# A change to a kernel

A Trainium2 kernel in Tile. Each change is traced through the code before it is run; then its result is given, and at the end why.

## The inputs

From the reference program:

~~~python
D_MODEL = 2048
BATCH = 1
SEQ = 256
DEPTH = 1
CHUNK = 64
PLE_DIM = 256
MIX_WIDTH = D_MODEL
SSM_WIDTH = MIX_WIDTH // 2
SSM_GROUP = 16
SSM_GROUPS = SSM_WIDTH // SSM_GROUP
SSM_STATE = 64
SB_WIDTH = MIX_WIDTH - SSM_WIDTH
SB_HEAD_DIM = 128
SB_HEADS = SB_WIDTH // SB_HEAD_DIM
Q_BLOCK = 128
D_FF = ((8 * D_MODEL // 3 + 255) // 256) * 256
EPS = 1e-6
DT_MIN = 1e-3
DT_MAX = 1e-1
LAMBDA_RE_MAX = -1e-4
kernel_name = "hybrid_s5_stickbreaking_macaron_layer"
_drawn_inputs = setup_inputs
def setup_inputs(seed: int = 0) -> dict:
    key = jax.random.key(seed)
    ks = iter(jax.random.split(key, 40))
    D, F = D_MODEL, D_FF
    G, H, P = SSM_GROUPS, SSM_GROUP, SSM_STATE
    def nrm(shape, scale):
        return scale * jax.random.normal(next(ks), shape, jnp.float32)
    def gain(n):
        return 1.0 + nrm((DEPTH, n), 0.02)
    n_idx = jnp.arange(P, dtype=jnp.float32)
    return {
        "x": nrm((BATCH, SEQ, D), 1.0),
        "p": nrm((DEPTH, BATCH, SEQ, PLE_DIM), 1.0),
        "ffn1_norm": gain(D),
        "ffn1_w_gate": nrm((DEPTH, D, F), D ** -0.5),
        "ffn1_w_up": nrm((DEPTH, D, F), D ** -0.5),
        "ffn1_w_down": nrm((DEPTH, F, D), F ** -0.5),
        "mix_norm": gain(D),
        "w_in": nrm((DEPTH, D, SSM_WIDTH + 3 * SB_WIDTH), D ** -0.5),
        "ssm_lambda_re": -0.5 + nrm((DEPTH, G, P), 0.01),
        "ssm_lambda_im": math.pi * jnp.broadcast_to(n_idx, (DEPTH, G, P)) + nrm((DEPTH, G, P), 0.01),
        "ssm_b_re": nrm((DEPTH, G, P, H), (2 * H) ** -0.5),
        "ssm_b_im": nrm((DEPTH, G, P, H), (2 * H) ** -0.5),
        "ssm_c_re": nrm((DEPTH, G, H, P), (2 * P) ** -0.5),
        "ssm_c_im": nrm((DEPTH, G, H, P), (2 * P) ** -0.5),
        "ssm_log_dt": jax.random.uniform(next(ks), (DEPTH, G), jnp.float32, math.log(DT_MIN), math.log(DT_MAX)),
        "ssm_d": nrm((DEPTH, SSM_WIDTH), 1.0),
        "ssm_w_glu": nrm((DEPTH, SSM_WIDTH, SSM_WIDTH), SSM_WIDTH ** -0.5),
        "ssm_b_glu": nrm((DEPTH, SSM_WIDTH), 0.01),
        "q_norm": gain(SB_HEAD_DIM),
        "k_norm": gain(SB_HEAD_DIM),
        "out_norm_ssm": gain(SSM_WIDTH),
        "out_norm_sb": gain(SB_WIDTH),
        "w_out": nrm((DEPTH, MIX_WIDTH, D), MIX_WIDTH ** -0.5),
        "ffn2_norm": gain(D),
        "ffn2_w_gate": nrm((DEPTH, D, F), D ** -0.5),
        "ffn2_w_up": nrm((DEPTH, D, F), D ** -0.5),
        "ffn2_w_down": nrm((DEPTH, F, D), F ** -0.5),
        "ple_norm": gain(D),
        "w_ple_gate": nrm((DEPTH, D, D), D ** -0.5),
        "w_ple_proj": nrm((DEPTH, PLE_DIM, D), PLE_DIM ** -0.5),
        "ple_post_norm": gain(D),
    }
def setup_inputs(seed=0):
    import zlib
    import numpy as np
    out = dict(_drawn_inputs(seed))
    spreads = {}
    factors = {'ffn1_norm': 7.188,
     'mix_norm': 4.053,
     'ssm_lambda_re': 200.0,
     'ssm_b_re': 3.282,
     'ssm_b_im': 3.354,
     'ssm_c_re': 3.289,
     'ssm_c_im': 3.296,
     'ssm_b_glu': 64.0,
     'q_norm': 8.0,
     'k_norm': 8.0,
     'out_norm_ssm': 58.72,
     'out_norm_sb': 51.536,
     'ffn2_norm': 24.95,
     'ple_norm': 64.0,
     'ple_post_norm': 200.0}
    for name, (base, spread) in spreads.items():
        noise = np.random.default_rng([zlib.crc32(name.encode()), seed]).standard_normal(out[name].shape)
        drawn = base * np.exp(spread * noise) if base else spread * noise
        out[name] = jnp.asarray(drawn.astype(out[name].dtype))
    for name, factor in factors.items():
        out[name] = (out[name] * factor).astype(out[name].dtype)
    return out
~~~

## The kernel

This version passes the check below. Parts that the changes do not touch are left out, as marked.

~~~python
import math
from contextlib import ExitStack, contextmanager
import concourse.bass as bass
import concourse.tile as tile
from concourse import mybir
from concourse._compat import with_exitstack
from concourse.masks import make_identity
F32 = mybir.dt.float32
F32R = mybir.dt.float32r
I32 = mybir.dt.int32
AF = mybir.ActivationFunctionType
ALU = mybir.AluOpType
AX = mybir.AxisListType
P = 128
# ... lines 15 to 23 left out
NB = 512
# ... lines 25 to 28 left out
def layer_kernel(ctx: ExitStack, tc: tile.TileContext, a: dict, shapes: dict, out: bass.AP):
    nc = tc.nc
    _, T, D = shapes["x"]
    F = shapes["ffn1_w_gate"][2]
    SW = shapes["ssm_d"][1]
# ... lines 34 to 38 left out
    TT = T // P
# ... lines 40 to 47 left out
    wp = ctx.enter_context(tc.tile_pool(name="wts", bufs=4))
    actp = ctx.enter_context(tc.tile_pool(name="act", bufs=1))
    comp = ctx.enter_context(tc.tile_pool(name="com", bufs=1))
    dramp = ctx.enter_context(tc.tile_pool(name="scratch", bufs=1, space=bass.MemoryType.DRAM))
    accp = ctx.enter_context(tc.tile_pool(name="acc", bufs=4, space=bass.MemoryType.PSUM))
    auxp = ctx.enter_context(tc.tile_pool(name="aux", bufs=2, space=bass.MemoryType.PSUM))
    count = [0]
    def uid(s):
        count[0] += 1
        return f"{s}_{count[0]}"
    def get(pool, tag, width=1024, bufs=1):
        return pool.tile([P, width], F32, tag=tag, name=uid(tag), bufs=bufs)
    def com(tag):
        return get(comp, tag, *{"sg": (1024, 1), "h": (1024, 2), "sq": (NB, 1), "mid": (2048, 1)}[tag])
    def phase(name):
        return tc.tile_pool(name=name, bufs=1, reuse_waits="tile")
    def aux(s="aux"):
        return auxp.tile([P, 1024], F32, tag="aux", name=uid(s))
    def acc(s="acc"):
        return accp.tile([P, NB], F32, tag="acc", name=uid(s))
    def small(n=8):
        return smp.tile([P, 8], F32, tag="sm", name=uid("sm"))[:, :n]
    def halves(kind):
        return [
            actp.tile([P, 4, T], F32R, tag=kind + s, name=uid(kind + s), bufs={"n": 4, "h": 2}[kind])
            for s in ("hi", "lo")
        ]
# ... lines 75 to 78 left out
    def step():
        for g in list(beside):
            if next(g, beside) is beside:
                beside.remove(g)
    def finish(g):
        for _ in g:
            pass
    def put_off(steps, fn, *args):
        def g():
            for _ in range(steps):
                yield
            fn(*args)
        return start(g())
# ... lines 92 to 101 left out
        nc.scalar.activation(tri_r, u, AF.Copy, scale=-1.0)
        nc.scalar.activation(late_r, u, AF.Copy, scale=-(2.0 ** 100))
        nc.scalar.copy(ident_r, ident)
        nc.scalar.activation(all_r, ones, AF.Copy, scale=-1.0)
    xt = [[], []]
    def place_x():
        for t in range(TT):
            x = wp.tile([P, ND, NB], F32, tag="raw", name=uid("x"), bufs=5)
            xt[t][:] = [x[:, n, :] for n in range(ND)]
    def fetch_x(rows):
        place_x()
        for n in range(ND):
            for t in range(TT):
                nc.gpsimd.dma_start(xt[t][n], rows[t * P : (t + 1) * P, n * NB : (n + 1) * NB])
# ... lines 116 to 120 left out
    def load_turned(n):
        turned = com("h" if n != 2 else "sg")
        (nc.scalar if n == 1 else nc.sync).dma_start(
            turned, a["turned"][:, NCOL + 4 * n * T : NCOL + (4 * n + 4) * T]
        )
        return turned
    widths = [KD] * 4 + [NH] * 4 + [1] * 2
    NCOL = sum(widths)
    gains = cpool.tile([P, NCOL + T], F32, name="gains")
    nc.scalar.dma_start(gains, a["turned"][:, : NCOL + T])
    def col(name, k, n=1):
        c0 = sum(widths[: COLUMNS.index(name)])
        return gains[:, c0 + k : c0 + k + n]
    def split(hi, lo, src, scale=None, pinned=False):
        if scale is None:
            copy = nc.scalar.copy(hi, src)
            if pinned:
                pin(copy)
            rest = nc.vector.tensor_tensor(out=lo, in0=src, in1=hi.bitcast(F32), op=ALU.subtract)
            return copy.ins, rest.ins
        else:
            split_each(hi.unsqueeze(1), lo.unsqueeze(1), src.unsqueeze(1), [scale])
    def split_each(hi, lo, src, scales):
        for j, scale in enumerate(scales):
            nc.scalar.activation(hi[:, j], src[:, j], AF.Copy, scale=scale)
        for j, scale in enumerate(scales):
            nc.vector.scalar_tensor_tensor(
                out=lo[:, j], in0=src[:, j], scalar=scale, in1=hi[:, j].bitcast(F32),
                op0=ALU.mult, op1=ALU.subtract,
# ... lines 150 to 162 left out
    def turn_blocks(mid, src, t, k0, nk):
        nc.vector.transpose(
            mid[:, :, t, k0 : k0 + nk, :].rearrange("p q f b -> p f q b"),
            src.rearrange("p (f q b) -> p f q b", f=nk, q=4),
        )
    def turn_quarters(out, mid, steps):
        def g():
            for _ in range(steps):
                yield
            for i in range(4):
                for q in range(4):
                    nc.sync.dma_start(
                        out[32 * q : 32 * q + 32].rearrange("p (t i w) -> p t i w", t=TT, i=4)[:, :, i],
                        mid[32 * i : 32 * i + 32, q].rearrange("p t f b -> p t (f b)"),
# ... lines 177 to 183 left out
    def warm_up(n):
        ps = aux()
        for _ in range(n):
            pin(nc.tensor.matmul(ps[:, :P], lhsT=ones, rhs=ones, start=True, stop=True))
    def quarter(w, kb, n0):
        return w[n0 // NB, kb].rearrange("p (j n) -> p j n", n=NB)
    def first_quarters(w, xn):
        rest = com("h")
        raws = [wp.tile([P, 4, NB], F32, tag="raw", name=uid("raw"), bufs=5) for _ in range(2)]
        src = [quarter(w, i, 0) for i in range(2)]
        for j in range(2):
            nc.sync.dma_start(raws[0][:, j, :], src[0][:, j, :])
        nc.scalar.dma_start(rest[:, : 3 * T], a["turned"][:, NCOL + T : NCOL + 4 * T])
        nc.sync.dma_start(raws[0][:, 2:, :], src[0][:, 2:, :])
        second = xn.laid(1)
        for j in range(0, 4, 2):
            nc.sync.dma_start(raws[1][:, j : j + 2, :], src[1][:, j : j + 2, :])
        part = halves("n")
        parts = [[wp.tile([P, 2, NB], F32R, tag=s, name=uid(s)) for s in ("whi", "wlo")] for _ in range(2)]
        for j in range(4):
            xj = rest[:, (j - 1) * T : j * T] if j else gains[:, NCOL:]
            xhi, xlo = (u[:, j, :] for u in part)
            whi, wlo = (u[:, j % 2, :] for u in parts[j // 2])
            gain = col(xn.gain, j)
            if j:
                pin(nc.scalar.activation(xhi, xj, AF.Copy, scale=gain))
            else:
                pin(nc.vector.tensor_scalar(xhi, xj, gain, None, op0=ALU.mult))
            pin(nc.scalar.copy(whi, raws[0][:, j, :]))
            pin(nc.vector.scalar_tensor_tensor(
                out=xlo, in0=xj, scalar=gain, in1=xhi.bitcast(F32), op0=ALU.mult, op1=ALU.subtract
            ))
            pin(nc.vector.tensor_tensor(out=wlo, in0=raws[0][:, j, :], in1=whi.bitcast(F32), op=ALU.subtract))
        xn.parts[0] = part
        xn.parted(1, second.rearrange("p (j s) -> p j s", j=4))
        return [(h, *parts[h]) for h in range(2)], weight_split(raws[1], 4)
    ring = [None, 0]
    def weight_pair():
        extra, i = ring
        ring[1] += 1
        pool, tags = (extra, ("shi", "slo")) if extra and i % 7 % 2 else (wp, ("whi", "wlo"))
        return [
            pool.tile([P, 2, NB], F32R, tag=s, name=uid(s), bufs=3 if pool is extra else None) for s in tags
        ]
    @contextmanager
    def sums_phase(name):
        with phase(name) as pool:
            yield pool
            ring[0] = None
    def weight_split(raw, nk, own=None):
        for h in range(nk // 2):
            if own:
                hi, lo = (own.tile([P, 2, NB], F32R, name=uid(s)) for s in ("whi", "wlo"))
            else:
                hi, lo = weight_pair()
            split(hi, lo, raw[:, 2 * h : 2 * h + 2, :])
            yield h, hi, lo
    def weight_halves(w, k0, nk, n0, own=None):
# ... lines 242 to 259 stand in the diff
            part = act(k0 // 4)
            quarter = first[k0 // 4] if k0 // 4 < len(first) else weight_halves(w, k0, min(4, nkt - k0), n0)
            for half in list(quarter):
                k = k0 + 2 * half[0]
                gemm_half(ps, (part, half), range(TT), k == 0, k + 2 == nkt)
                if first and half[0] == 0 and k0 + 4 < nkt:
                    act(k0 // 4 + 1)
                step()
        return ps
    def gemm_pair(act, ws, nkt):
        ps = [[acc(), acc()] for _ in ws]
        last = nkt // 4 - 1
        for ks in (range(last - 1), (last - 1,), (last,)):
            for (w, n0), banks in zip(ws, ps):
                for k in ks:
                    part = act(k)
                    for half in list(weight_halves(w, 4 * k, 4, n0)):
                        gemm_half(banks, (part, half), range(TT), k + half[0] == 0, k == last and half[0] == 1)
                        step()
                if last in ks:
                    yield banks
    def gemm_resident(act, w, n0, nkt, own, own_k, parts=1):
        halves = []
        for k0 in range(0, nkt, 4):
            part = act(k0 // 4)
            for half in weight_halves(w, k0, min(4, nkt - k0), n0, own=own if k0 < own_k else None):
                halves.append((part, half))
        for t in range(TT):
            n = parts if t == TT - 1 else 1
            for c in range(n):
                ps = acc()[:, : NB // n]
                for i, half in enumerate(halves):
                    gemm_half({t: ps}, half, (t,), i == 0, i == len(halves) - 1, slice(c * NB // n, (c + 1) * NB // n))
                yield ps
    class Normed:
        def __init__(self, gain, laid=None, kinds="nnnn", late=1):
            self.early = ND - late
            self.kinds = kinds
            self.gain = gain
            self.laid = laid
            self.parts = {}
            self.mid = None
            self.ss = [small(ND) for _ in range(TT)]
            self.r = None
        def block(self, n):
            if self.laid:
                ps = self.laid(n)
            elif n < self.early:
                if n % 2 == 0 or self.mid is None:
                    self.mid = com("mid")
                mid = self.mid[:, n % 2 * 1024 : n % 2 * 1024 + 1024].rearrange(
                    "p (q t f b) -> p q t f b", q=4, t=TT, b=32
                )
                out = com("h")
                for t in range(TT):
                    turn_blocks(mid, xt[t][n], t, 0, 4)
                soon = n >= ND - 2
                turn_quarters(out, mid, 4 if soon else 6)
                put_off(9 if soon else 11, self.parted, n, by_tile(out, 4))
                put_off(1, self.squares, n)
                return
            else:
                ps = aux()
                for t in range(TT):
                    for j in range(4):
                        pin(nc.tensor.transpose(
                            ps[:, j * T + t * P : j * T + (t + 1) * P], xt[t][n][:, j * P : (j + 1) * P], ident
                        ))
            self.parted(n, ps.rearrange("p (j s) -> p j s", j=4))
            if not self.laid:
                put_off(1, self.squares, n)
        def parted(self, n, turned):
            hi, lo = halves(self.kinds[n])
            views = (hi, lo) if len(turned.shape) == 3 else (in_32(u) for u in (hi, lo))
            split_each(*views, turned, [col(self.gain, 4 * n + j) for j in range(4)])
            self.parts[n] = (hi, lo)
        def squares(self, n):
            for t in range(TT):
                pin(nc.scalar.activation(com("sq"), xt[t][n], AF.Square, accum_out=self.ss[t][:, n : n + 1]))
            if n == ND - 1:
                s = small(TT)
                for t in range(TT):
                    nc.vector.tensor_reduce(out=s[:, t : t + 1], in_=self.ss[t], axis=AX.X, op=ALU.add)
                self.r = rsqrt_mean(s, D, TT)
        def __call__(self, k):
            if k not in self.parts:
                self.block(k)
            return self.parts[k]
        def rs(self, t):
            return self.r[:, t : t + 1]
    def whole_rows(pool, parts, pinned=False):
        hi, lo = parts
        u = pool.tile([P, 2, NB], F32, tag="sum", name=uid("whole"), bufs=2)
        added = nc.vector.tensor_tensor(
            out=u.rearrange("p j n -> p (j n)"), in0=hi.bitcast(F32).rearrange("p j t -> p (j t)"),
            in1=lo.bitcast(F32).rearrange("p j t -> p (j t)"), op=ALU.add,
        )
        if pinned:
            pin(added)
        return u.rearrange("p j n -> p (j n)").rearrange("p (j x b) -> p j x b", j=4, b=32)
    def sum_forms(pool, u, kind="n"):
        sums = pool.tile([P, 2, NB], F32, tag="sum", name=uid("rows"), bufs=2)
        s = sums.rearrange("p j n -> p (j n)").rearrange("p (z j x b) -> p z j x b", z=4, j=2, b=32)
        (a11, a21), (a12, a22) = ([u[:, k : k + 2, 4 * t : 4 * t + 4] for t in range(TT)] for k in (0, 2))
        for z, (x, y, op) in enumerate((
            (a21, a22, ALU.subtract), (s[:, 0], a11, ALU.subtract),
            (a11, a21, ALU.subtract), (a12, s[:, 1], ALU.add),
        )):
            nc.vector.tensor_tensor(out=s[:, z], in0=x, in1=y, op=op)
        both = halves(kind)
        split(*both, sums.rearrange("p j n -> p (j n)").rearrange("p (z t) -> p z t", z=4))
        return both
    class Seven:
        def __init__(self, act, sums, ws, pool, turns):
            self.act, self.sums, self.ws, self.pool, self.turns = act, sums, ws, pool, turns
            self.banks = {}
            self.begun = set()
        def bank(self, z):
            if z not in self.banks:
                if z in (1, 2, 4, 5):
                    self.banks[z] = acc()
                else:
                    double = aux()
                    for i, zz in enumerate((6, 7) if z in (6, 7) else (3, 8)):
                        self.banks[zz] = double[:, i * NB : (i + 1) * NB]
                    self.banks[6.7 if z in (6, 7) else 3.8] = double
            return self.banks[z]
        def begin(self, z):
            fresh = z not in self.begun
            self.begun.add(z)
            return fresh
        def product(self, z, left, src, final):
            self.multiply(z, left, self.prepare(src), final)
        def prepare(self, src):
            hi, lo = weight_pair()
            self.last = split(hi, lo, src)
            return hi, lo
        def multiply(self, z, left, parts, final):
            hi, lo = parts
            ps = self.bank(z)
            begin = self.begin(z)
            lh, ll = left
            for j in range(2):
                nc.tensor.matmul(ps, lhsT=lh[j], rhs=hi[:, j], start=begin and j == 0, stop=False)
                nc.tensor.matmul(ps, lhsT=ll[j], rhs=hi[:, j], start=False, stop=False)
            for j in range(2):
                nc.tensor.matmul(ps, lhsT=lh[j], rhs=lo[:, j], start=False, stop=z in final and j == 1)
        def add(self, x, y):
            t = self.pool.tile([P, 2, NB], F32, tag="sum", name=uid("sum"), bufs=2)
            nc.vector.tensor_tensor(out=t, in0=x, in1=y, op=ALU.add)
            return t
        def load(self, kb):
            raws = []
            for w, n0 in self.ws:
                raw = wp.tile([P, 4, NB], F32, tag="raw", name=uid("raw"), bufs=5)
                nc.sync.dma_start(raw, quarter(w, kb, n0))
                raws.append(raw)
            return [raw[:, 2 * h : 2 * h + 2, :] for raw in raws for h in range(2)]
        def lefts(self, kb):
            parts, sums = self.act(kb), self.sums(kb)
            def whole(k, t):
                return [[u[:, 2 * k + j, t * P : (t + 1) * P] for j in range(2)] for u in parts]
            def summed(z):
                return [[u[:, z, j * P : (j + 1) * P] for j in range(2)] for u in sums]
            return whole, summed
        def single(self, kb, one, six, seven):
            b11, b21, b12, b22 = self.load(kb)
            whole, summed = self.lefts(kb)
            final = shared
            t1 = self.add(b11, b12)
            nc.gpsimd.dma_start(b12, b22, accum_op=ALU.add)
            self.product(1, whole(0, 0), b11, final)
            self.product(5, summed(0), t1, final)
            step()
            t2 = self.add(t1, b22)
            self.product(2, whole(1, 0), b21, final)
            parts = self.prepare(t2)
            nc.scalar.copy(one, self.bank(1))
            self.banks[6] = self.bank(1)
            self.multiply(6, summed(1), parts, final)
            step()
            t4 = self.add(t2, b21)
            self.product(4, whole(1, 1), t4, final)
            self.product(3, summed(3), b22, final)
            step()
            copied, rest = self.last
            with tc.issue_after(rest):
                added = nc.vector.tensor_tensor(out=six, in0=self.bank(6), in1=one, op=ALU.add)
            with tc.issue_after(copied), tc.issue_after(added.ins):
                parts = self.prepare(b12)
            self.banks[7] = self.bank(1)
            self.multiply(7, summed(2), parts, final)
            put_off(0, nc.vector.tensor_tensor, seven, self.bank(7), six, ALU.add)
            step()
        def chunk(self, kb, final=()):
            if ring[0] is None:
                ring[:] = [self.turns, 0]
            b11, b21, b12, b22 = self.load(kb)
            whole, summed = self.lefts(kb)
            t1 = self.add(b11, b12)
            nc.gpsimd.dma_start(b12, b22, accum_op=ALU.add)
            self.product(1, whole(0, 0), b11, final)
            self.product(5, summed(0), t1, final)
            step()
            t2 = self.add(t1, b22)
            self.product(6, summed(1), t2, final)
            t4 = self.add(t2, b21)
            self.product(4, whole(1, 1), t4, final)
            step()
            self.product(2, whole(1, 0), b21, final)
            self.product(3, summed(3), b22, final)
            copied, rest = self.last
            step()
            with tc.issue_after(copied), tc.issue_after(rest):
                self.product(7, summed(2), b12, final)
            step()
        def column(self, side, kbs, final=False):
            zs = ((2, 4), (3, 8))[side]
            w, n0 = self.ws[side]
            for kb in kbs:
                part = self.act(kb)
                for half in list(weight_halves(w, 4 * kb, 4, n0)):
                    end = final and kb == kbs[-1] and half[0] == 1
                    for t in range(TT):
                        ps = self.bank(zs[t])
# ... lines 485 to 490 stand in the diff
        pools = ExitStack()
        early = 6 if bg else 0
        alone = (3, 5) if bg else ()
        sevens = pools.enter_context(sums_phase(f"sums{i}"))
        hp = pools.enter_context(phase(f"h{i}"))
        side = ExitStack()
        prep = bg(side) if bg else None
        turns = sevens
        sums = []
        mids = {}
        def turned(hp, f, hh):
            pair, n_pair = f // 2, min(2, NF - f // 2 * 2) * 4
            if f % 2 == 0:
                mids[pair] = com("mid")[:, : 128 * TT * n_pair].rearrange(
                    "p (q t f b) -> p q t f b", q=4, t=TT, b=32
                )
            for t in range(TT):
                turn_blocks(mids[pair], hh[:, t * NB : (t + 1) * NB], t, f % 2 * 4, 4)
            if f % 2 or f == NF - 1:
                hf = get(hp, f"hT{pair}", T * n_pair)
                turn_quarters(hf, mids[pair], 8)
                hT.append(by_tile(hf, n_pair))
        for f in range(NF):
            for kb, (at, steps) in enumerate(((2, 8), (5, 11))):
                if bg and f == at:
                    put_off(steps, lambda kb: sums.append(sum_forms(sevens, whole_rows(sevens, xn(kb), pinned=True), "h")), kb)
            if prep and f == early:
                finish(prep)
                side.close()
# ... lines 520 to 525 stand in the diff
                def opened(s, g=gate_cols, u=up_cols):
                    nc.scalar.copy(g[0], s.bank(1))
                    nc.vector.tensor_tensor(out=u[0], in0=s.bank(6), in1=g[0], op=ALU.add)
                    nc.vector.tensor_tensor(out=u[1], in0=s.bank(7), in1=u[0], op=ALU.add)
                def gated(s, g=gate_cols, u=up_cols, hh=hh):
                    for z, (ps, other) in enumerate(((s.bank(2), g[0]), (s.bank(4), u[1]))):
                        nc.vector.tensor_tensor(out=g[z], in0=ps, in1=other, op=ALU.add)
                        nc.scalar.activation(g[z], g[z], AF.Silu, scale=xn.rs(z))
                    v = hh.rearrange("p (t n) -> p t n", t=TT)
                    nc.vector.tensor_tensor(
                        out=v, in0=s.bank(5).unsqueeze(1).to_broadcast([P, TT, NB]), in1=v, op=ALU.subtract
                    )
                s = Seven(xn, lambda kb: sums[kb], ((wg, f * NB), (wu, f * NB)), sevens, turns)
                if f == 0:
                    sums.append(sum_forms(sevens, whole_rows(sevens, xn(0))))
                    s.column(0, (1,))
                    s.column(1, (1,))
                    s.chunk(0, shared)
                    put_off(0, opened, s)
# ... lines 545 to 551 stand in the diff
                else:
                    s.chunk(0)
                    s.column(0, (2, 3))
                    s.chunk(1, (*shared, 2, 4))
                    put_off(0, opened, s)
                put_off(0, gated, s)
                def ended(s, g=gate_cols, u=up_cols, hh=hh, f=f, hp=hp):
                    nc.vector.tensor_tensor(out=hh, in0=s.banks[3.8], in1=hh, op=ALU.add)
                    for t in range(TT):
                        nc.vector.scalar_tensor_tensor(
                            out=u[t], in0=u[t], scalar=xn.rs(t), in1=g[t], op0=ALU.mult, op1=ALU.mult
                        )
                    put_off(2, turned, hp, f, hh)
                s.column(1, (1, 2, 3) if f in alone else (2, 3) if f else (3,), True)
                if f in alone:
                    put_off(0, ended, s)
                else:
                    ended(s)
                continue
            def gate():
                for t in range(TT):
                    nc.scalar.activation(sg[:, t * NB : (t + 1) * NB], pg[t], AF.Silu, scale=xn.rs(t))
            first = ()
            if f == 0:
                warm_up(10)
                first = first_quarters(wg, xn)
            pg = gemm_block(xn, wg, f * NB, KD, first)
            sg = com("sg")
            if f == 0:
                for n in range(ND):
                    put_off(n, load_x, n)
                    put_off(n + 2, xn.squares, n)
                put_off(6, gate)
            else:
                gate()
            pu = gemm_block(xn, wu, f * NB, KD)
            if prep and f == 0:
                start(prep)
            hh = com("h")
            for t in range(TT):
                nc.vector.scalar_tensor_tensor(
                    out=hh[:, t * NB : (t + 1) * NB], in0=pu[t], scalar=xn.rs(t),
                    in1=sg[:, t * NB : (t + 1) * NB], op0=ALU.mult, op1=ALU.mult,
                )
            put_off(2, turned, hp, f, hh)
        fetch_x(a["x"][0] if bg else scr_x)
        def rows(k):
            return hT[k // 2][:, k % 2 * 4 : k % 2 * 4 + 4]
        def act(k):
            hi, lo = halves("h")
            split(in_32(hi), in_32(lo), rows(k))
            return hi, lo
        def gather(x, ps, scale):
            nc.vector.scalar_tensor_tensor(out=x, in0=ps, scalar=scale, in1=x, op0=ALU.mult, op1=ALU.add)
        def opened(s, n):
            sg = com("sg")
            one, six = sg[:, :NB], sg[:, NB:]
            nc.scalar.copy(one, s.bank(1))
# ... lines 610 to 623 left out
        parts, forms = {}, {}
        def kept(kb):
            if kb not in parts:
                if len(parts) == 2:
                    del parts[next(iter(parts))]
                parts[kb] = act(kb)
            return parts[kb]
        def summed(kb):
            if kb not in forms:
                forms[kb] = sum_forms(sevens, rows(kb))
            return forms.pop(kb) if kb == 0 or n else forms[kb]
        for n in range(0, ND, 2):
            def end(side):
                m = n + side
                for t, z in enumerate(((2, 4), (3, 8))[side]):
                    gather(xt[t][m], s.bank(z), 0.5)
                put_off(0 if m == ND - 2 or m == ND - 1 and m < nxt.early else 2, nxt.block, m)
            s = Seven(kept, summed, ((wd, n * NB), (wd, (n + 1) * NB)), sevens, turns)
            plan = plans[n // 2]
            left = sum(kind == "s" for kind, _ in plan)
            for kind, kb in plan:
                final = (kind, kb) == plan[-1]
                if kind == "f":
                    forms[kb] = sum_forms(sevens, rows(kb))
                    continue
                if kind == "s":
                    left -= 1
                    s.chunk(kb, () if left else shared)
                    if not left:
                        put_off(0, opened, s, n)
                    continue
                for side in range(2):
                    s.column(side, (kb,) if kind == "c" else kb[:: 1 - 2 * side], final)
                    if final:
                        end(side)
        pools.close()
    NQ = NR // 8
    scr = {
        name: [dramp.tile([P, 1024], F32, name=f"scr_{name}_{q}") for q in range(NQ)] for name in ("m1", "cp", "rot")
# ... lines 663 to 666 left out
    def s5_prep(pools):
# ... lines 668 to 670 left out
        V, tt, ts, stt = nc.vector, nc.vector.tensor_tensor, nc.vector.tensor_scalar, nc.vector.scalar_tensor_tensor
# ... lines 672 to 699 left out
        ts(lr, lr, LAMBDA_RE_MAX, None, op0=ALU.min)
# ... lines 701 to 706 left out
        ts(t0, t0, MAGIC, None, op0=ALU.subtract)
# ... lines 708 to 712 left out
        nc.scalar.activation(t1, th, AF.Sin, scale=0.5)
# ... lines 714 to 765 left out
        ps = aux()
# ... lines 767 to 805 left out
        for _ in range(2):
# ... lines 807 to 821 left out
        def load(q):
            bc, bt, coef = get(sub, "bc", 512, 2), get(sub, "bt"), get(sub, "coef")
            nc.sync.dma_start(bc, a["ssm_bc"][:, q * 512 : (q + 1) * 512])
            nc.sync.dma_start(bt, a["ssm_b_turned"][:, q * 1024 : (q + 1) * 1024])
            for g in range(2):
                for z in range(SL):
                    p0 = 64 * g + HC * z
                    nc.gpsimd.dma_start(coef[p0 : p0 + HC, :], cfs[g, z, q].partition_broadcast(HC))
            return bc, bt, coef
# ... lines 831 to 833 left out
        for _ in range(2):
            yield
        for q in range(NQ):
# ... lines 837 to 874 left out
            both = [u.rearrange("p (i c) -> p i c", i=2) for u in temps(1024)]
# ... lines 876 to 902 left out
        for _ in range(3):
# ... lines 904 to 930 left out
    def s5_main(pool, zpool):
# ... lines 932 to 935 left out
        def load(q, names):
            for n in names:
                ld[q][n] = get(pool, n, 1024, 2 if n == "rot" else 1)
                nc.sync.dma_start(ld[q][n], scr[n][q])
# ... lines 940 to 945 left out
        def quarter(w, e, i):
            return w[:, e * 512 + i * 256 : e * 512 + (i + 1) * 256]
# ... lines 948 to 970 left out
        def both(w):
            return w.rearrange("p (e i c) -> p e i c", e=2, i=2)
        def turns(q, i):
# ... lines 974 to 1064 left out
    HB = NB // DH
    def qk_block(pool, dst, n, ps, xn, scale):
        qs, sq = com("sg"), com("h")
# ... lines 1068 to 1086 left out
    def qk_scale(pool, dst, n, pt, scale):
        dst[n] = get(pool, f"{'q' if dst is qT else 'k'}{n}")
        copy = nc.scalar.activation(dst[n], pt, AF.Copy, scale=scale)
        if dst is kT and n == 1:
            pin(copy)
    def attn_scores(pool, begins):
        W = NB + 2 * P
# ... lines 1094 to 1099 left out
        def scores(hp):
            n, h0 = hp // 2, (hp % 2) * 2
            ps = aux()
            for d in diag(ps):
                pin(nc.tensor.matmul(
                    d, lhsT=ident_r, rhs=late_r.unsqueeze(1).to_broadcast([P, 2, P]), start=True, stop=False,
                    skip_group_check=True,
# ... lines 1107 to 1127 left out
        def parts(hp):
            ps, sp = st[hp]
            hi = pool.tile([P, W], F32R, tag="sph", name=uid("sph"), bufs=2)
            lo = pool.tile([P, W], F32R, tag="spl", name=uid("spl"), bufs=2)
            split(hi, lo, sp)
            st[hp] = ps, (hi, lo)
        def passes(hp):
            ps, both = st[hp]
# ... lines 1136 to 1149 left out
        for hp, b in enumerate(begins):
            for steps, stage in ((0, scores), (2, exps), (4, logs), (5, parts), (7, passes), (9, weights)):
                put_off(b + steps, stage, hp)
    def rms(steps, sq_acc, n):
        res = []
        def sums():
# ... lines 1156 to 1165 left out
    def add_square(pool, total, src, first):
        if first:
            nc.scalar.activation(total, src, AF.Square)
        else:
            sq = get(pool, "sqp", T, 6)
            nc.scalar.activation(sq, src, AF.Square)
            nc.gpsimd.tensor_tensor(out=total, in0=total, in1=sq, op=ALU.add)
    def attn_out(pool, n, parts, sq_acc):
        ps = aux()
        for h in range(HB):
            hh = n * HB + h
# ... lines 1177 to 1186 left out
        def evacuate():
            hi, lo = halves("n")
# ... lines 1189 to 1195 left out
    def glu_in(zs, k):
        both = halves("h")
# ... lines 1198 to 1202 left out
    def glu(pool, zs):
        w = a["ssm_w_glu"]
        sq_acc = get(pool, "sqg", T)
        parts = []
        for n in range(SW // NB):
            ps = [acc(), acc()]
            for k0 in range(0, SW // P, 4):
                zhi, zlo = zs[k0 // 4]
                for h, hi, lo in weight_halves(w, k0, 4, n * NB):
                    for part in range(2):
                        for j in range(2):
                            kt = k0 + 2 * h + j
                            for c in range(4):
# ... lines 1216 to 1218 left out
                                if part == 0:
# ... lines 1220 to 1223 left out
                                    nc.tensor.matmul(
                                        o, lhsT=hi[:, j, cs], rhs=zlo[:, zj, :], start=False, stop=False,
                                        skip_group_check=True,
# ... lines 1227 to 1233 left out
            sg, y = com("sg"), com("h")
            hi, lo = halves("n")
# ... lines 1236 to 1286 left out
    both = gemm_pair(lambda k: yss[k], [(sides[0], n * NB) for n in range(2)], SW // P)
    for n, side in ((0, 0), (1, 0), (0, 1), (1, 1), (2, 0), (2, 1), (3, 0), (3, 1)):
        y, r = ((yss, rss), (ysb, rsb))[side]
        ps = next(both) if n < 2 and not side else gemm_block(lambda k: y[k], sides[side], n * NB, SW // P)
# ... lines 1291 to 1304 left out
    def fetch_p():
        rows = com("sq")
# ... lines 1307 to 1324 left out
    def gate_block(ps):
        gate = com("h")
# ... lines 1327 to 1330 left out
        ps = gemm_block(lambda k: pT, a["w_ple_proj"], n * NB, PD // P)
        for t in range(TT):
            ple(n, t, gate, ps[t])
    wg = a["w_ple_gate"]
# ... lines 1335 to 1346 left out
        for t, (ps, other) in enumerate(((s.bank(2), h0[0]), (s.bank(4), h1[1]))):
# ... lines 1348 to 1350 left out
    with sums_phase("sums3") as sevens:
        forms = {1: sum_forms(sevens, whole_rows(sevens, npl(1)), "h")}
# ... lines 1353 to 1370 left out
    gate = com("h")
    gates = gemm_resident(npl, a["w_ple_gate"], n * NB, KD, own, KD - 8)
    projs = gemm_resident(lambda k: pT, a["w_ple_proj"], n * NB, PD // P, own, PD // P, 2)
    def add(t, n_, r):
        x, g = xt[t][n_], es[n_][:, t * NB : (t + 1) * NB]
        nc.vector.scalar_tensor_tensor(out=x, in0=g, scalar=r, in1=x, op0=ALU.mult, op1=ALU.add)
        nc.sync.dma_start(out[0, t * P : (t + 1) * P, n_ * NB : (n_ + 1) * NB], x)
# ... lines 1378 to 1389 left out
    W = NB // 2
    early, part, ms, root, r, tmp = (small(1) for _ in range(6))
    nc.vector.tensor_reduce(out=early, in_=ss[t][:, : ND - 1], axis=AX.X, op=ALU.add)
    nc.vector.tensor_scalar(early, early, 1.0 / D, EPS, op0=ALU.mult, op1=ALU.add)
    cols = [slice(t * NB + c * W, t * NB + (c + 1) * W) for c in range(2)]
# ... lines 1395 to 1411 left out
    both = aux()
    pin(nc.tensor.matmul(both[:, :NB], lhsT=ident, rhs=xt[t][by_pe], start=True, stop=False, skip_group_check=True))
    for _ in range(10):
        pin(nc.tensor.matmul(
            both[:, NB:], lhsT=ident_r, rhs=pT[0].rearrange("p j t -> p (j t)"), start=True, stop=True,
            skip_group_check=True,
        ))
    both = both[:, :NB]
# ... lines 1420 to 1424 left out
    nc.scalar.activation(diag, ident, AF.Copy, scale=r)
    nc.tensor.matmul(
        both, lhsT=diag, rhs=es[by_pe][:, t * NB : (t + 1) * NB], start=False, stop=True, skip_group_check=True
# ... lines 1428 to 1442 left out
def laid_out(inputs):
    import numpy as np
    a = {n: np.asarray(v) for n, v in inputs.items()}
    def turned(v):
        return v.T.reshape(-1, P, v.shape[0]).transpose(1, 0, 2).reshape(P, -1)
    def halves(v):
        v = v.reshape(-1, 2, *v.shape[1:]).copy()
        v[1::2] = v[1::2, ::-1].copy()
        v = v.reshape(-1, 4, 2, *v.shape[1:]).swapaxes(1, 2).reshape(v.shape)
        return np.moveaxis(v, 0, 2).reshape(P, v.shape[0], *v.shape[3:])
# ... lines 1453 to 1464 left out
    def by_quarters(w):
        k, n = w.shape
        rows = min(4 * P, k)
# ... lines 1468 to 1471 left out
    step = order[:P]
# ... lines 1473 to 1504 left out
~~~

## The check

Each version is built for the chip and then run in the instruction-level simulator with its race detector on. The run must end, and the outputs must be finite and agree with the reference within bounds. A version can fail by a data race, a semaphore race, a deadlock, NaN or inf, wrong values, a read of memory that it has not written, or a refusal by the build. The simulator fills memory that was never written with NaN and refuses most reads of bytes that still belong to an earlier tile. Tile gives a tile its slot at its first write; tiles of one tag take their slots in the order in which the code first writes them, while other ready work may be reordered; a deadlock over slots is found when the kernel is built. The race detector takes semaphore waits and drains, with what follows from them, as order. Queue order serves between TensorE's matmuls and transposes, except in the row-tile case below; on another engine it does not order a compute instruction's write after an earlier compute instruction's read, whatever the distance. It also counts as data races, when nothing orders them, two engines on one PSUM bank and 32-partition quadrant, reads included; two matmuls from different row tiles of one tiling mode into one bank and quadrant; and two Pool instructions in which different Q7 cores both read or both write the same 16 partitions, the cores being counted from each operand's start partition. A wait on an engine's compute instruction covers its earlier compute instructions. Most reads of SBUF or PSUM bytes last written under another tensor's name are refused, padding included.

## Change 1, to the kernel above

~~~diff
--- before.py
+++ after.py
@@ -242,18 +242,24 @@
         raw = wp.tile([P, 4, NB], F32, tag="raw", name=uid("raw"), bufs=5)
         nc.sync.dma_start(raw[:, :nk, :], quarter(w, k0 // 4, n0))
         return weight_split(raw, nk, own)
-    def gemm_half(ps, half, ts, start, stop, cols=slice(0, NB)):
+    def gemm_half(ps, half, ts, start, stop, cols=slice(0, NB), any_group=False):
         (ahi, alo), (h, hi, lo) = half
         for j in range(2):
             for t in ts:
                 lh = ahi[:, 2 * h + j, t * P : (t + 1) * P]
                 ll = alo[:, 2 * h + j, t * P : (t + 1) * P]
-                nc.tensor.matmul(ps[t], lhsT=lh, rhs=hi[:, j, cols], start=start and j == 0, stop=False)
-                nc.tensor.matmul(ps[t], lhsT=ll, rhs=hi[:, j, cols], start=False, stop=False)
+                nc.tensor.matmul(
+                    ps[t], lhsT=lh, rhs=hi[:, j, cols], start=start and j == 0, stop=False, skip_group_check=any_group
+                )
+                nc.tensor.matmul(
+                    ps[t], lhsT=ll, rhs=hi[:, j, cols], start=False, stop=False, skip_group_check=any_group
+                )
         for j in range(2):
             for t in ts:
                 lh = ahi[:, 2 * h + j, t * P : (t + 1) * P]
-                nc.tensor.matmul(ps[t], lhsT=lh, rhs=lo[:, j, cols], start=False, stop=stop and j == 1)
+                nc.tensor.matmul(
+                    ps[t], lhsT=lh, rhs=lo[:, j, cols], start=False, stop=stop and j == 1, skip_group_check=any_group
+                )
     def gemm_block(act, w, n0, nkt, first=()):
         ps = [acc(), acc()]
         for k0 in range(0, nkt, 4):
@@ -485,6 +491,107 @@
                         gemm_half({t: ps}, (part, half), (t,), self.begin(zs[t]), end)
                     step()
     shared = (1, 5, 6, 7)
+    def wide_forms(pool, wholes, kind="n"):
+        (a11, a21), (a12, a22) = ([u[:, :, 4 * t : 4 * t + 4] for t in range(TT)] for u in wholes)
+        pairs, first = [], None
+        for z in (0, 2):
+            sums = pool.tile([P, 2, NB], F32, tag="sum", name=uid("rows"), bufs=2)
+            s = sums.rearrange("p j n -> p (j n)").rearrange("p (z j x b) -> p z j x b", z=2, j=4, b=32)
+            if z == 0:
+                first = s
+            for i, (x, y) in enumerate(((a21, a22), (a11, s[:, 0])) if z == 0 else ((a11, a21), (a12, first[:, 1]))):
+                nc.vector.tensor_tensor(out=s[:, i], in0=x, in1=y, op=ALU.subtract)
+            pairs.append(sums)
+        forms = []
+        for sums in pairs:
+            both = halves(kind)
+            split(*both, sums.rearrange("p j n -> p (j n)").rearrange("p (z t) -> p z t", z=4))
+            forms.append([u.rearrange("p j t -> p (j t)").rearrange("p (z j t) -> p z j t", z=2, t=P) for u in both])
+        return forms
+    class Wide:
+        def __init__(self, act, forms, ws, pool, turns):
+            self.act, self.forms, self.ws, self.pool, self.turns = act, forms, ws, pool, turns
+            self.last = None
+        def load(self, side, kb):
+            w, n0 = self.ws[side]
+            raw = wp.tile([P, 4, NB], F32, tag="raw", name=uid("raw"), bufs=5)
+            nc.sync.dma_start(raw, quarter(w, kb, n0))
+            return [raw[:, 2 * h : 2 * h + 2, :] for h in range(2)]
+        def prepare(self, src):
+            parts = []
+            for u in src:
+                hi, lo = weight_pair()
+                self.last = split(hi, lo, u)
+                parts.append((hi, lo))
+            return parts
+        def whole(self, kb, t):
+            return [[u[:, j, t * P : (t + 1) * P] for j in range(4)] for u in self.act(kb)]
+        def summed(self, z):
+            return [[u[:, z % 2, j] for j in range(4)] for u in self.forms[z // 2]]
+        def multiply(self, ps, left, parts, start):
+            lh, ll = left
+            for h, (hi, lo) in enumerate(parts):
+                for j in range(2):
+                    k = 2 * h + j
+                    nc.tensor.matmul(
+                        ps, lhsT=lh[k], rhs=hi[:, j], start=start and k == 0, stop=False, skip_group_check=True
+                    )
+                    nc.tensor.matmul(ps, lhsT=ll[k], rhs=hi[:, j], start=False, stop=False, skip_group_check=True)
+                for j in range(2):
+                    nc.tensor.matmul(
+                        ps, lhsT=lh[2 * h + j], rhs=lo[:, j], start=False, stop=h == 1 and j == 1,
+                        skip_group_check=True,
+                    )
+            step()
+        def handed(self, out, ps):
+            nc.scalar.activation(out, ps, AF.Copy, scale=-1.0)
+        def seven(self):
+            if ring[0] is None:
+                ring[:] = [self.turns, 0]
+            b11, b12 = self.load(0, 0), self.load(1, 0)
+            b22, b21 = self.load(1, 1), self.load(0, 1)
+            b2, b5 = acc(), acc()
+            p = self.prepare(b11)
+            self.multiply(b2, self.whole(0, 0), p, True)
+            t = [self.pool.tile([P, 2, NB], F32, tag="sum", name=uid("sum"), bufs=2) for _ in range(2)]
+            def add(x, y):
+                for h in range(2):
+                    nc.vector.tensor_tensor(out=t[h], in0=x[h], in1=y[h], op=ALU.add)
+            add(b11, b12)
+            for h in range(2):
+                nc.gpsimd.dma_start(b12[h], b22[h], accum_op=ALU.add)
+            p = self.prepare(t)
+            self.multiply(b5, self.summed(0), p, True)
+            double = aux()
+            b3, b8 = double[:, :NB], double[:, NB:]
+            add(t, b22)
+            p = self.prepare(t)
+            self.handed(b3, b2)
+            self.multiply(b3, self.summed(1), p, False)
+            p = self.prepare(b21)
+            self.multiply(b2, self.whole(1, 0), p, False)
+            b4 = acc()
+            p = self.prepare(b12)
+            self.handed(b4, b3)
+            self.multiply(b4, self.summed(2), p, False)
+            add(t, b21)
+            p = self.prepare(b22)
+            self.multiply(b3, self.summed(3), p, False)
+            p = self.prepare(t)
+            self.handed(b8, b4)
+            self.multiply(b4, self.whole(1, 1), p, False)
+            self.banks = ((b2, b4), (b3, b8))
+            self.double, self.five = double, b5
+        def column(self, side, kbs):
+            w, n0 = self.ws[side]
+            for kb in kbs:
+                part = self.act(kb)
+                for half in list(weight_halves(w, 4 * kb, 4, n0)):
+                    for t in range(TT):
+                        gemm_half(
+                            {t: self.banks[side][t]}, (part, half), (t,), False, kb == kbs[-1] and half[0] == 1, any_group=True
+                        )
+                    step()
     def ffn(i, xn, nxt, bg=None):
         wg, wu, wd = (a[f"ffn{i}_w_{s}"] for s in ("gate", "up", "down"))
         hT = []
@@ -520,6 +627,30 @@
                 prep = None
                 turns = pools.enter_context(phase(f"turns{i}"))
                 hp = pools.enter_context(phase(f"h{i}b"))
+            if not bg and f:
+                s = Wide(xn, sums, ((wg, f * NB), (wu, f * NB)), sevens, turns)
+                s.seven()
+                sg, hh, five = com("sg"), com("h"), com("sq")
+                def fifth(s=s, five=five):
+                    nc.scalar.copy(five, s.five)
+                def gate(s=s, sg=sg):
+                    for t in range(TT):
+                        nc.scalar.activation(sg[:, t * NB : (t + 1) * NB], s.banks[0][t], AF.Silu, scale=xn.rs(t))
+                put_off(0, fifth)
+                s.column(0, (2, 3))
+                put_off(1, gate)
+                s.column(1, (2, 3))
+                nc.vector.tensor_tensor(
+                    out=hh.rearrange("p (t n) -> p t n", t=TT), in0=s.double.rearrange("p (t n) -> p t n", t=TT),
+                    in1=five.unsqueeze(1).to_broadcast([P, TT, NB]), op=ALU.add,
+                )
+                for t in range(TT):
+                    cols = slice(t * NB, (t + 1) * NB)
+                    nc.vector.scalar_tensor_tensor(
+                        out=hh[:, cols], in0=hh[:, cols], scalar=xn.rs(t), in1=sg[:, cols], op0=ALU.mult, op1=ALU.mult
+                    )
+                put_off(2, turned, hp, f, hh)
+                continue
             if f >= early or f in alone:
                 sg, hh = com("sg"), com("h")
                 gate_cols, up_cols = ([u[:, t * NB : (t + 1) * NB] for t in range(TT)] for u in (sg, hh))
@@ -545,7 +676,7 @@
                     s.column(0, (2,))
                     s.column(1, (2,))
                     s.column(0, (3,), True)
-                    sums.append(sum_forms(sevens, whole_rows(sevens, xn(1))))
+                    sums = wide_forms(sevens, [whole_rows(sevens, xn(kb)) for kb in range(2)])
                 elif f in alone:
                     s.single(0, gate_cols[0], *up_cols)
                     s.column(0, (1, 2, 3), True)
~~~

### Trace

1. Hunks, in the diff's order.
   - `gemm_half` gains `any_group`, passed as `skip_group_check`. Operands and flags stay the same.
   - `wide_forms`: from `wholes` (two `sum` tiles) makes two more `sum` tiles, then two `halves` pairs.
   - `Wide`: four `raw` loads per f, two `sum` tiles, weight pairs, PSUM tiles b2, b5, b4 (acc) and one `aux` double (b3, b8). `handed` writes PSUM from ScalarE, and later matmuls accumulate onto it.
   - `ffn`: a `Wide` branch for `not bg and f`, using `sg`, `h`, `sq`.
   - At f = 0 the second `sum_forms` becomes `wide_forms(sevens, [whole_rows(sevens, xn(kb)) for kb in range(2)])`.

2. `gemm_half`. The default is False, so older callers are unaffected. In `Wide.column` it is called with start False, so it adds onto banks opened in `seven`. The flag changes no arithmetic, so this closes.

3. Is the algebra of `seven` right? `wide_forms` gives s0 = A21-A22, s1 = A11-s0, s2 = A11-A21, s3 = A12-s1.
   - b2 = A11·b11. b3 = -b2 + s1·(b11+b12+b22).
   - b2 then gains A12·b21, which is gate for t = 0.
   - b4 = -b3 + s2·(b12+b22). The hand-over of b3 stands before s3·b22 is added to it. b3 then gains s3·b22.
   - b8 = -b4, and then b4 gains A22·(b11+b12+b22+b21).
   - In b4 the b11 coefficient is A11 - (A11-A21+A22) + A22 = A21. For b12 it is -(A11-A21+A22) + (A11-A21) + A22 = 0, wait-free of b22 likewise, and b21 has A22.

4. Correction to the wording of step 3: the b22 coefficient is computed as b12's is and is 0. The sign used there is the hand-over: b4 begins as A11·b11 - s1·t2, which matches.
   - b3 plus b5 (s0·(b11+b12)): b11 gives -A11+s1+s0 = 0. b12 gives s1+s0 = A11. b22 gives s1+s3 = A12.
   - b8 plus b5: b11 gives -A21+... with -A11+s1+s0 = 0. b12 gives s1-s2+s0 = A21. b22 gives s1-s2 = A22.
   - All four outputs are right, with b5 added to both halves by the broadcast `five`.

5. Do matmuls with start False add onto the ScalarE seed? The Trainium skill's PSUM page says ScalarE writes leave the written-bits alone, and a matmul without `first_mm` adds only where the bit is set. At f = 0, `Seven` opens banks 1, 2, 4, 5 in the four acc slots, all 512 columns, and banks 3, 8, 6, 7 in the two aux slots, also whole. Those leave every bit set. A PE transpose in `Normed.block` clears its bank's bits and sets 128 columns; if `xn(3)` were turned between `Seven`'s aux tiles and the f = 1 double, some bits could be clear. Where the ffn2 blocks are turned is in left-out lines, so this remains open.

6. Loads and PSUM slots in `seven`. Four `raw` tiles against `bufs=5` fit. acc holds b2, b5, b4 out of 4, and aux holds one of 2. The accumulate DMA on b12 comes after `add(b11, b12)` reads it, and `prepare(b12)` comes later; Tile orders both by the tile's accesses. The two `t` tiles are the two `sum` slots, rewritten in place. `fifth` puts b5 into `sq`, [128, 512], exactly NB wide, before the final add. This closes.

7. Now the `sum` tag in `wide_forms` itself. Which tiles are live together?
   - `whole_rows` makes `pool.tile([P, 2, NB], F32, tag="sum", ..., bufs=2)`. The list comprehension makes two before `wide_forms` starts: w0 (kb 0) and w1 (kb 1). Their additions are the first writes, so w0 and w1 take both slots.
   - In the loop at z = 0, `sums = pool.tile(..., tag="sum", ..., bufs=2)` is tile r0, in the same pool `sevens`. Its first write is `a21 - a22`, reading w0 and w1.
   - At z = 2, r1 is a fourth tile. It reads `a11`, `a21` of w0, then `a12` of w1 and `first[:, 1]` of r0.

8. Can a slot come free before r0's first write? w0 is released only after all its accessors, which include r1's `a11 - a21`. w1 is released only after r1's `a12 - first[:, 1]`. That last one also reads r0. So r0's first write waits for w0 or w1, and w1's last reader needs r0 written. w0's last reader writes r1, which itself needs a slot and is first written after r0 in code order.

9. Could something widen the tag? `phase` opens with `bufs=1`, and `whole_rows`, `sum_forms`, `Seven.add`, `Wide.seven` and `wide_forms` all give `bufs=2` for `sum`. In the earlier path each `sum_forms(sevens, whole_rows(...))` holds one whole and one rows tile, two in all, so two slots served. Here four tiles overlap: w0, w1 and r0 must be live together. No printed line gives a third slot.

10. Is this code reached? The f == 0 branch under `f >= early` runs only when `early = 0`, thus without `bg`. The first whole/rows pair of kb 0 at f = 0 is released earlier and does not help. The call runs at trace time once, unconditionally in that branch. The cycle r0 → w0/w1 → r1/r0 exists on every schedule.

11. The rest, briefly. `halves("n")` is taken twice by `wide_forms`, where one `sum_forms` took it once; the previous form pair of kb 0 is no longer read after f = 0, and the kinds of `xn` are in left-out lines. In `handed`, ScalarE writes fp32 to PSUM, which is legal. The final add reads one PSUM tensor and one SBUF tensor, also legal.

12. Weighing. The written-bits question of step 5 is only possible. The slot cycle of steps 7 to 9 is certain and is found while the kernel is built, before any value is computed. The forecast is a deadlock over the two `sum` slots at `wide_forms`' first rows tile.

Verdict before the run: it deadlocks (chance of passing: 4 in 100).

### Result

The version deadlocked.

~~~text
DeadlockException: Deadlock detected!
Tile rows_1665_9396 (needed by I-9397, InstTensorTensor from kernel.py::503) is waiting for a slot of tag 'sum' of pool 'sums2' (bufs=2); all of that tag's slots are held by whole_1663_9392, whole_1664_9394.
Tile raw_1723_9658 (needed by I-9659, InstDMACopy from kernel.py::243) is waiting for a slot of tag 'raw' of pool 'wts' (bufs=5); all of that tag's slots are held by raw_1676_9452, raw_1677_9454, raw_1678_9456, raw_1679_9458, raw_1718_9623.
If the tiles on a line above must be live at the same time, raise bufs= for their tag or give some of them another tag.
  line 1630, in kernel: with tile.TileContext(nc) as tc:
~~~

## Trying a fix

Steps 7 to 9 found it: `rows_1665_9396` is r0, while `whole_1663_9392` and `whole_1664_9394` are w0 and w1, holding both `sum` slots of `sums2`. The `raw_1723_9658` line follows from that stall. The repair must form the differences without further `sum` tiles.

~~~diff
--- before.py
+++ after.py
@@ -494,18 +494,11 @@
     def wide_forms(pool, wholes, kind="n"):
         (a11, a21), (a12, a22) = ([u[:, :, 4 * t : 4 * t + 4] for t in range(TT)] for u in wholes)
-        pairs, first = [], None
-        for z in (0, 2):
-            sums = pool.tile([P, 2, NB], F32, tag="sum", name=uid("rows"), bufs=2)
-            s = sums.rearrange("p j n -> p (j n)").rearrange("p (z j x b) -> p z j x b", z=2, j=4, b=32)
-            if z == 0:
-                first = s
-            for i, (x, y) in enumerate(((a21, a22), (a11, s[:, 0])) if z == 0 else ((a11, a21), (a12, first[:, 1]))):
-                nc.vector.tensor_tensor(out=s[:, i], in0=x, in1=y, op=ALU.subtract)
-            pairs.append(sums)
+        for o, x, y in ((a22, a21, a22), (a21, a11, a21), (a11, a11, a22), (a12, a12, a11)):
+            nc.vector.tensor_tensor(out=o, in0=x, in1=y, op=ALU.subtract)
         forms = []
-        for sums in pairs:
+        for rows in wholes:
             both = halves(kind)
-            split(*both, sums.rearrange("p j n -> p (j n)").rearrange("p (z t) -> p z t", z=4))
-            forms.append([u.rearrange("p j t -> p (j t)").rearrange("p (z j t) -> p z j t", z=2, t=P) for u in both])
+            split(*both, rows.rearrange("p j x b -> p j (x b)"))
+            forms.append(both)
         return forms
     class Wide:
@@ -528,5 +521,6 @@
             return [[u[:, j, t * P : (t + 1) * P] for j in range(4)] for u in self.act(kb)]
         def summed(self, z):
-            return [[u[:, z % 2, j] for j in range(4)] for u in self.forms[z // 2]]
+            pair, t = ((1, 1), (0, 0), (0, 1), (1, 0))[z]
+            return [[u[:, j, t * P : (t + 1) * P] for j in range(4)] for u in self.forms[pair]]
         def multiply(self, ps, left, parts, start):
             lh, ll = left
~~~

The four differences overwrite the quarters of w0 and w1 in an order that reads each old value before it is lost, so two `sum` slots serve and no space is added. w0 then holds s1 and s2, w1 holds s3 and s0, as the new `summed` indexes them. The remaining risks are the written-bits under the ScalarE seeds, open in step 5, and the `halves` slots for forms beside `xn`. Both look likely to hold. Chance of passing: 77 in 100.

The patched version passed the check.

The run confirms that in-place differences end the deadlock and that the new `summed` indexing gives values within bounds; the patched version was not run on a chip. The patch cures the fault. It gives up the untouched wholes, so `a21` and `a11` are overwritten only after their earlier readers, and leaves `wide_forms`' `pool` unused. The cause's "must form the differences without further `sum` tiles" is too strong: the message also offers more `bufs` or another tag.

## Why change 1 failed

The rule comes from the message and from Tile's release of a tile after all its accessors: a new tile of a tag needs a slot at its first write, and two wholes and two rows tiles that overlap need four. Before the change, each `sum_forms(sevens, whole_rows(...))` held one whole and one rows tile, and its whole ended before the next pair, so `bufs=2` served.

On a chip. The build stops while the instructions are being ordered, so no program exists and nothing reaches a chip.

The trace in hindsight. The forecast of the deadlock was right. Steps 7 to 9 decided it and hold.

Step 1 is false where it gives "four `raw` loads per f". `seven` makes four, and the two `column` calls over (2, 3) make four more, so eight per f.

Step 5 left open whether the banks seeded by `handed` have their bits set, resting partly on left-out lines. The patched version keeps `handed` and gives right values in the simulator, so no fault of that kind showed there. Step 11's doubt about `halves("n")` is settled likewise: the patched version still takes two pairs and builds. The second message line, on `raw`, was not forecast; that tag was left alone and the patched version builds, so it was a consequence of the stall.

To carry over. Wherever code makes a tile of a tag while earlier tiles of that tag still have uses to come, count every tile of the tag that must be live together, the consumer's own included, against `bufs`. A helper called in a list before its results are consumed is one such place.
